# A change to a kernel

A Trainium2 kernel in raw Bass. Each change is traced through the code before it is run; then its result is given, and at the end why.

## The inputs

From the reference program:

~~~python
D_MODEL = 1024
BATCH = 1
SEQ = 256
DEPTH = 2
N_A_LAYERS = DEPTH // 2
N_B_LAYERS = DEPTH - N_A_LAYERS
LRU_WIDTH = D_MODEL
LRU_HEADS = 8
LRU_BLOCK = LRU_WIDTH // LRU_HEADS
CONV_WIDTH = 4
LRU_C = 8.0
ATTN_HEADS = 16
ATTN_HEAD_DIM = 64
ATTN_WIDTH = ATTN_HEADS * ATTN_HEAD_DIM
Q_BLOCK = 128
PEER_HEADS = 8
PEER_NKEYS = 128
PEER_EXPERTS = PEER_NKEYS * PEER_NKEYS
PEER_TOPK = 16
PEER_QDIM = 256
PEER_HALF = PEER_QDIM // 2
PEER_CHUNK = 128
PLE_DIM = 256
EPS = 1e-6
DEPTH_2 = 1
D_ATTN = D_MODEL // 2
HEAD_DIM_A = 64
N_HEADS_A = D_ATTN // HEAD_DIM_A
DILATED_PAIRS = ((128, 1), (512, 4), (2048, 16))
D_REC = D_MODEL - D_ATTN
HGRN_EXPAND = 128
N_HEADS_R = D_REC // HGRN_EXPAND
HEAD_DIM_R = D_REC // N_HEADS_R
HGRN_CHUNK = 32
D_FORGET = N_HEADS_R * HGRN_EXPAND
D_IN = 3 * D_ATTN + 2 * D_FORGET + 2 * D_REC
N_EXPERTS = 32
TOP_K = 4
D_FF = D_MODEL
SWIGLU_LIMIT = 7.0
SWIGLU_ALPHA = 1.702
MOE_BLOCK = 128
_drawn_inputs = setup_inputs
def setup_inputs(seed=0):
    out = dict(first_inputs(seed))
    for name, value in second_inputs(seed + 1).items():
        if name != "x":
            out[name + "_2"] = value
    return out
def setup_inputs(seed=0):
    import zlib
    import numpy as np
    out = dict(_drawn_inputs(seed))
    spreads = {}
    factors = {'a_b_r': 5.425,
     'a_b_i': 5.209,
     'norm_ffn': 2.799,
     'norm_ple': 4.641,
     'hgrn_lb_2': 3.028,
     'hgrn_norm_w_2': 2.674,
     'g_post_ffn_2': 3.97,
     'b_router_2': 2.669,
     'b_gu_2': 8.0,
     'b_down_2': 8.0}
    for name, (base, spread) in spreads.items():
        noise = np.random.default_rng([zlib.crc32(name.encode()), seed]).standard_normal(out[name].shape)
        drawn = base * np.exp(spread * noise) if base else spread * noise
        out[name] = __import__('jax').numpy.asarray(drawn.astype(out[name].dtype))
    for name, factor in factors.items():
        out[name] = (out[name] * factor).astype(out[name].dtype)
    return out
~~~

## The kernel

This version passes the check below. Parts that the changes do not touch are left out, as marked.

~~~python
from contextlib import ExitStack
import numpy as np
# ... lines 3 to 8 stand in the diff
ACT = mybir.ActivationFunctionType
AX = mybir.AxisListType
P = 128
T = 256
TT = T // P
D = 1024
KC = D // P
EPS = 1e-6
HEADS = 16
PH = 8
NK = 128
TOPK = 16
E2 = 32
# ... lines 22 to 28 stand in the diff
STREAM = (
    ("a_in", 4, "AA"), ("a_gates", 1, "A" * 8), ("a_out", 2, "DD"),
# ... lines 31 to 35 left out
    ("ada", 12, "DD"), ("mix_in", 7, ("AA", "AA", "AA", "DD", "AA", "AA", "DD")), ("mix_out", 2, "DD"),
    ("moe", 6, ("D", "D", "D", "DAAA", "A", "A")),
# ... lines 38 to 54 stand in the diff
        "ada0", "ada1", "ada2", "ada3", "ada4", "ada5")
# ... lines 56 to 58 left out
def constant_tables():
# ... lines 60 to 75 left out
    iota = np.tile(np.arange(32, dtype=np.float32), (P, 1))
    small = np.concatenate([np.eye(P, dtype=np.float32), np.tile(np.arange(P, dtype=np.float32), (P, 1))], 1)
    late = np.concatenate([mask, tri, one, neg, cnt, rec, reset, iota], 1)
# ... lines 79 to 85 stand in the diff
    with ExitStack() as ctx:
        def sb(name, shape, dt=F32):
            return ctx.enter_context(nc.sbuf_tensor(name, shape, dt))
        def sem(name):
# ... lines 90 to 97 stand in the diff
        vecs = sb("vecs", [P, len(VECS), 8])
        ss = sb("ss", [P, 2])
        ms = sb("ms", [P, 2])
# ... lines 101 to 114 stand in the diff
        cabf = sb("cabf", [P, 2, TOPK])
        tiny = sb("tiny", [P, 16, 8])
# ... lines 117 to 137 stand in the diff
        lru = [region(8448 + 2048 * i, KC, T) for i in range(6)]
        gate_sb = region(2048, TT, D)
# ... lines 140 to 201 left out
        sgm = region(14848, 2, 2, P)
# ... lines 203 to 209 stand in the diff
        x_loaded = sem("x_loaded")
        small_loaded = sem("small_loaded")
        var_ready, std_ready, hs_ready = sem("var_ready"), sem("std_ready"), sem("hs_ready")
        turned, xT_ready = sem("turned"), sem("xT_ready")
        pads_ready, conv_ready, spl_ready = sem("pads_ready"), sem("conv_ready"), sem("spl_ready")
        expl_ready = sem("expl_ready")
        tanh_ready, sqrt_ready, gated_ready = sem("tanh_ready"), sem("sqrt_ready"), sem("gated_ready")
# ... lines 217 to 223 stand in the diff
        o_done, o_taken = sem("o_done"), sem("o_taken")
        cond_sig, cond_ready, diag_ready, row_done, row_taken = (
            sem("cond_sig"), sem("cond_ready"), sem("diag_ready"), sem("row_done"), sem("row_taken"))
        silu_sig, silu_taken = sem("silu_sig"), sem("silu_taken")
        da_done, da_in, da_exp, da_p, da_turned, da_copied, da_o, da_taken = [sem(f"dil_{n}") for n in (
            "scores", "max", "exp", "probs", "turned", "copied", "out", "taken")]
        lb_in, lb_sig, f_ready, logf_ready, b_ready, eb_ready, kd_ready = [sem(f"rec_{n}") for n in (
            "lb_in", "lb_sig", "f", "logf", "b", "exp", "kd")]
        kdt_done, kdt_taken, am_done, am_taken, delta_done, state_ready, ro_done = [sem(f"rec_{n}") for n in (
            "kdt_done", "kdt_taken", "am_done", "am_taken", "delta_done", "state", "out")]
        moe_loaded, logits_done, gexp2_in, gexp2_out, g_ready, gT_done, gT_ready, bd_done, act_ready, sig_ready = [
            sem(f"moe_{n}") for n in ("loaded", "logits", "exp_in", "exp_out", "gates", "gates_turned", "gatesT",
                                      "bias_out", "act", "sigmoid")]
        blocks_ready, first_S, gather0_done, gather0_taken, S_ready, moe_done = [sem(f"moe_{n}") for n in (
            "blocks", "first_onehot", "gather0_done", "gather0_taken", "onehot", "done")]
        member_ready, ranks_done = sem("moe_member"), sem("moe_ranks")
        y_ready, out_stored = sem("y_ready"), sem("out_stored")
        block = ctx.enter_context(nc.Block())
# ... lines 242 to 269 stand in the diff
            load(FIRST["a_gates"], d["a_gates"], words=16 * P)
# ... lines 271 to 279 left out
            n0 = FIRST["moe"]
            w = d["moe"]
            for s in range(RING):
# ... lines 283 to 302 stand in the diff
                    pe.wait_ge(act_took if TILE_ENGINE[m - 3] == "A" else dve_took, TILE_NTH[m - 3])
            def features(stage, s, rhs, free=bank_free, extra=0, n=None):
                n = FIRST[stage] + s if n is None else n
                w = slot_in(n, extra).rearrange("p (k f) -> p k f", k=KC)
                m = ENDS[n] - 2
                for t in range(2):
                    free(m + t)
                    for f in range(2):
                        c = (2 * t + f) * P
                        for k in range(KC):
                            mm = pe.matmul(psum[:, (m + t) % 3, f * T:(f + 1) * T], w[:, k, c:c + P], rhs[:, k, :],
                                           start=(k == 0), stop=(k == KC - 1))
                    mm.then_inc(tile_done, 1)
            def tokens(stage, s, lhs, free=bank_free, extra=0, n=None):
# ... lines 317 to 319 left out
                for t in range(TT):
# ... lines 321 to 324 left out
                    mm.then_inc(tile_done, 1)
            def turn(i, src=hs):
                pe.wait_ge(hs_ready, 2 * (i + 1))
                for b in range(4):
                    for k in range(2):
                        for t in range(TT):
                            c = (2 * b + k) * P
# ... lines 332 to 337 stand in the diff
            for s in range(4):
                features("a_in", s, xT)
# ... lines 340 to 352 left out
            def peer(l, i):
                turn(i)
                pe.wait_ge(xT_ready, 4 * (i + 1) + 4 * l)
# ... lines 356 to 359 left out
                pe.wait_ge(act_took, TILE_NTH[m - 1])
                for g in range(8):
                    bank_free(m + g)
                    for f in range(4):
                        j = 4 * (g % 4) + f
# ... lines 365 to 412 stand in the diff
                for s in range(2):
                    tokens(f"ple_gate{l}", s, xT)
# ... lines 415 to 536 left out
            for c in range(7):
# ... lines 538 to 544 left out
                if c in (2, 6):
                    t = c // 4
                    pe.wait_ge(state_ready, 4 * (c + 1))
                    for a in range(REC_HEADS):
                        o = psum[:, 6 + t, a * P:(a + 1) * P]
                        pe.matmul(o, am[:, a, t, :], vr[:, t, a * P:(a + 1) * P], start=True, stop=False,
                                  skip_group_check=True)
# ... lines 552 to 606 left out
            n0, m0 = FIRST["moe"], tile0("moe")
            n = pe.value_load(blocks[0:1, 0:1], min_val=E2, max_val=2 * E2)
            with pe.Fori(0, n) as i:
                def free(m):
                    j = m - m0
                    if j < 3:
                        pe.wait_ge(act_took, i * 5 + (TILE_NTH[m + 6] - 5))
                    elif TILE_ENGINE[m - 3] == "A":
                        pe.wait_ge(act_took, i * 5 + TILE_NTH[m - 3])
# ... lines 616 to 627 stand in the diff
                        scatter(False)
# ... lines 629 to 632 left out
                mm.then_inc(tile_done, 1)
                free(m0 + 5)
                free(m0 + 6)
                for mm in gather(lambda b: (m0 + 5 + b) % 3):
# ... lines 637 to 647 stand in the diff
            spread(4)
        @block.scalar
        def _(act):
            act.dma_start(small[:], d["small"]).then_inc(small_loaded, 16)
            act.dma_start(vecs[:], d["vecs"]).then_inc(small_loaded, 16)
            def tile_in(m, plus=0):
                act.wait_ge(tile_done, plus + (m + 1))
                return psum[:, m % 3, :]
            def root(i):
                act.wait_ge(var_ready, i + 1)
# ... lines 658 to 663 stand in the diff
            m = tile0("a_in")
            for g in range(4):
                act.activation(gy[:, 2 * g:2 * g + 2, :], two(tile_in(m + g)), ACT.Gelu_apprx_tanh).then_inc(act_took, 1)
            act.wait_ge(pads_ready, 1)
            for g in range(4, 8):
                act.activation(xb[:, 2 * g - 8:2 * g - 6, 3:3 + T], two(tile_in(m + g)), ACT.Copy).then_inc(act_took, 1)
# ... lines 670 to 684 left out
            def peer(l, i):
                root(i)
                m = tile0(f"peer_q{l}")
                for g in range(8):
                    act.activation(qT[:, 2 * g:2 * g + 2, :], two(tile_in(m + g)), ACT.Copy).then_inc(act_took, 1)
                m = tile0(f"peer_keys{l}")
# ... lines 691 to 720 stand in the diff
                m = tile0(f"ple_gate{l}")
                for g in range(4):
                    act.activation(gate_sb[:, g % 2, (g // 2) * 512:(g // 2 + 1) * 512], tile_in(m + g),
                                   ACT.Sigmoid).then_inc(act_took, 1)
# ... lines 725 to 801 left out
            m = tile0("moe")
# ... lines 803 to 818 left out
        def _(dve):
            def tile_in(m, plus=0):
                dve.wait_ge(tile_done, plus + (m + 1))
                return psum[:, m % 3, :]
# ... lines 823 to 838 left out
            def gains(i, gain, gain2=None, shift=None):
                for b in range(4):
# ... lines 841 to 846 left out
                    if shift is None:
                        j.then_inc(xT_ready, 1)
                if gain2 is not None:
                    dve.drain().then_inc(xT_ready, 4)
                if shift is not None:
                    dve.drain()
# ... lines 853 to 858 stand in the diff
            dve.drain()
# ... lines 860 to 925 left out
            def peer(l, i):
# ... lines 927 to 984 stand in the diff
                    dve.tensor_reduce(sums[:, t, :], cval[:, t], AX.X, ALU.add)
# ... lines 986 to 992 left out
                dve.wait_ge(pick_turned, l + 1)
# ... lines 994 to 1007 stand in the diff
                    x = acts[:, :, bass.ds(at, 4)]
# ... lines 1009 to 1015 left out
                for g in range(60, 64):
# ... lines 1017 to 1022 stand in the diff
                        o = h[:, t, c * 512:(c + 1) * 512]
                        dve.tensor_tensor(o, o, psum[:, 4 + 2 * t + c, :], ALU.add)
                dve.drain()
            def ple(l, i):
# ... lines 1027 to 1030 left out
                dve.wait_ge(act_took, TILE_NTH[m - 1])
# ... lines 1032 to 1298 left out
            m = tile0("moe")
# ... lines 1300 to 1333 left out
        def _(pool):
# ... lines 1335 to 1346 left out
def kernel(**inputs):
# ... lines 1348 to 1361 left out
    out["peer_wq"] = np.stack([_columns(w) for w in a["peer_w_q"]])
# ... lines 1363 to 1369 stand in the diff
    out["ple_proj"] = np.ascontiguousarray(
# ... lines 1371 to 1374 left out
    out["bo"] = _columns(a["b_w_o"][0])
# ... lines 1376 to 1385 stand in the diff
    out["br"] = a["b_router_2"]
# ... lines 1387 to 1392 left out
~~~

## The check

Each version is built for the chip and then run in the instruction-level simulator with its race detector on. The run must end, and the outputs must be finite and agree with the reference within bounds. A version can fail by a data race, a semaphore race, a deadlock, NaN or inf, wrong values, a read of memory that it has not written, or a refusal by the build. The simulator fills memory that was never written with NaN and refuses most reads of bytes that still belong to an earlier tile.

## Change 1, to the kernel above

~~~diff
--- before.py
+++ after.py
@@ -3,6 +3,7 @@
 import concourse.bass as bass
 from concourse import mybir
 F32 = mybir.dt.float32
+F32R = mybir.dt.float32r
 U32 = mybir.dt.uint32
 I32 = mybir.dt.int32
 ALU = mybir.AluOpType
@@ -22,7 +23,10 @@
 DIL_HEADS = 8
 REC_HEADS = 4
 CHUNK = 32
-RING = 3
+RING = 2
+UNIT = 512
+UNITS = 8
+PARTS = 3
 SLOT = 4096
 NEG = -3.0e38
 SC = 0.125
@@ -38,17 +42,19 @@
 )
 BLOCK_TILES = 9
 def stream_plan():
-    first, ends, engine, nth = {}, [], [], []
+    first, ends, engine, nth, unit = {}, [], [], [], {}
     count = {"A": 0, "D": 0, "-": 0}
     for stage, slots, who in STREAM:
         first[stage] = len(ends)
+        if stage.startswith(("peer_u", "peer_v")):
+            unit[stage] = UNITS * 32 * len(unit)
         for s in range(slots):
             for e in (who[s] if isinstance(who, tuple) else who):
                 count[e] += 1
                 engine.append(e)
                 nth.append(count[e])
             ends.append(len(engine))
-    return first, ends, engine, nth
+    return first, ends, engine, nth, unit
 VECS = ("norm_mix0", "norm_mix1", "kv_norm", "norm_ffn0", "norm_ffn1", "norm_ple0", "norm_ple1", "final_norm",
         "conv0", "conv1", "conv2", "conv3", "conv_b", "b_r", "b_i", "lam",
         "g_pre_mix", "g_post_mix", "g_pre_ffn", "g_post_ffn", "mix_norm", "c", "lb",
@@ -79,7 +85,8 @@
     assert late.shape[1] == C_END
     return small, late
 def build(nc, d):
-    FIRST, ENDS, TILE_ENGINE, TILE_NTH = stream_plan()
+    FIRST, ENDS, TILE_ENGINE, TILE_NTH, FIRST_UNIT = stream_plan()
+    SPLIT = {FIRST[k] + s: FIRST_UNIT[k] + UNITS * s for k in FIRST_UNIT for s in range(32)}
     def tile0(stage):
         s = FIRST[stage]
         return ENDS[s - 1] if s else 0
@@ -90,8 +97,21 @@
             return ctx.enter_context(nc.semaphore(name))
         ring = sb("ring", [P, RING, SLOT])
         big = sb("big", [P, 32768])
+        def region(at, *shape):
+            n = int(np.prod(shape))
+            v = big[:, at:at + n]
+            if len(shape) == 2:
+                return v.rearrange("p (a b) -> p a b", a=shape[0])
+            if len(shape) == 3:
+                return v.rearrange("p (a b c) -> p a b c", a=shape[0], b=shape[1])
+            return v
         h = sb("h", [P, TT, D])
-        xT = sb("xT", [P, KC, T])
+        xT = region(20480, KC, T)
+        whi = sb("whi", [P, PARTS, UNIT], F32R)
+        wlo = sb("wlo", [P, PARTS, UNIT], F32R)
+        xhi = sb("xhi", [P, KC * T], F32R)
+        xlo = sb("xlo", [P, KC * T], F32R)
+        zero = sb("zero", [P, P])
         small = sb("small", [P, 2 * P])
         ident = small[:, 0:P]
         iota = small[:, P:2 * P]
@@ -101,14 +121,15 @@
         std = sb("std", [P, 2])
         rstd = sb("rstd", [P, 2])
         pick = sb("pick", [P, 3, TT, P])
-        pickT = sb("pickT", [P, 3, T])
+        scratch = sb("scratch", [P, 3 * T])
+        pickT = scratch[:].rearrange("p (a b) -> p a b", a=3)
         cval = sb("cval", [P, TT, PH, TOPK])
         sv = sb("sv", [P, 2, TOPK])
         si = sb("si", [P, 2, TOPK], U32)
         sif = sb("sif", [P, 2, TOPK])
-        keys_in = sb("keys_in", [P, 2, NK])
-        work = sb("work", [P, TOPK, TOPK])
-        cand = sb("cand", [P, TOPK, TOPK])
+        keys_in = scratch[:, 0:T].rearrange("p (a b) -> p a b", a=2)
+        work = scratch[:, T:2 * T].rearrange("p (a b) -> p a b", a=TOPK)
+        cand = scratch[:, 2 * T:3 * T].rearrange("p (a b) -> p a b", a=TOPK)
         cv = sb("cv", [P, TOPK])
         ci = sb("ci", [P, TOPK], U32)
         cab = sb("cab", [P, 2, TOPK], U32)
@@ -117,21 +138,15 @@
         psum = ctx.enter_context(nc.psum_tensor("psum", [P, 8, 512], F32))
         def V8(name):
             return vecs[:, V[name], :]
-        def region(at, *shape):
-            n = int(np.prod(shape))
-            v = big[:, at:at + n]
-            if len(shape) == 2:
-                return v.rearrange("p (a b) -> p a b", a=shape[0])
-            if len(shape) == 3:
-                return v.rearrange("p (a b c) -> p a b c", a=shape[0], b=shape[1])
-            return v
         hs = region(0, TT, D)
         acts = region(0, NK, T)
         scores = region(112 * T, TT, 16, NK)
         qT = region(96 * T, 16, T)
-        xflat = xT[:].rearrange("p a b -> p (a b)")
-        hot = xflat.rearrange("p (b r k n) -> p b r k n", b=2, r=2, k=4)
-        vstage = xflat.rearrange("p (b c) -> p b c", b=2)
+        xh3, xl3 = (v[:].rearrange("p (k t) -> p k t", k=KC) for v in (xhi, xlo))
+        hot1 = xhi[:, 0:1024].rearrange("p (b k n) -> p b k n", b=2, k=4)
+        hot2 = [v.rearrange("p (b k n) -> p b k n", b=2, k=4) for v in (xhi[:, 1024:2048], xlo[:, 0:1024])]
+        gate_hi = xlo[:, 1024:1024 + T]
+        vhi, vlo = (v[:].rearrange("p (b c) -> p b c", b=2) for v in (xhi, xlo))
         gy = region(2048, KC, T)
         xb = region(4096, KC, T + 3)
         xc = region(4096 + KC * (T + 3), KC, T)
@@ -203,7 +218,12 @@
         lin = region(15360, 2, 2, P)
         row2 = region(16384, D)
         acc = region(18432, TT, D)
-        loaded = [sem(f"slot_loaded{i}") for i in range(RING)]
+        loaded = [sem(f"half_loaded{i}") for i in range(2 * RING)]
+        half_done = sem("half_done")
+        hi_ready, lo_ready = sem("hi_ready"), sem("lo_ready")
+        part_room = sem("part_room")
+        xhi_ready, xlo_ready, vhi_ready, vlo_ready = sem("xhi_ready"), sem("xlo_ready"), sem("vhi_ready"), sem("vlo_ready")
+        hot1_ready = sem("hot1_ready")
         tile_done = sem("tile_done")
         act_took = sem("act_took")
         dve_took = sem("dve_took")
@@ -217,7 +237,7 @@
         topk_done, gexp_in, gexp_out = sem("topk_done"), sem("gexp_in"), sem("gexp_out")
         pick_ready, pick_turned, pickT_ready = sem("pick_ready"), sem("pick_turned"), sem("pickT_ready")
         hot_ready, wmat_done, gated_acts = sem("hot_ready"), sem("wmat_done"), sem("gated_acts")
-        vstage_ready, residual_ready = sem("vstage_ready"), sem("residual_ready")
+        zero_ready = sem("zero_ready")
         p_loaded, late_loaded = sem("p_loaded"), sem("late_loaded")
         z_done, zabs_ready, zlog_ready, lm_ready = sem("z_done"), sem("zabs_ready"), sem("zlog_ready"), sem("lm_ready")
         suffix_done, aexp_in, aexp_out, a_ready = sem("suffix_done"), sem("aexp_in"), sem("aexp_out"), sem("a_ready")
@@ -242,28 +262,35 @@
         @block.sync
         def _(sp):
             sp.dma_start(h[:], d["x"][0].rearrange("(a p) d -> p a d", p=P)).then_inc(x_loaded, 16)
-            def load(n, src, words=SLOT, free_at=None):
-                if n >= RING:
-                    sp.wait_ge(tile_done, ENDS[n - RING] if free_at is None else free_at)
-                sp.dma_start(ring[:, n % RING, 0:words], src).then_inc(loaded[n % RING], 16)
+            def half(n, f, src, words=SLOT):
+                at = f * words // 2
+                sp.dma_start(ring[:, n % RING, at:at + words // 2], src[:, at:at + words // 2]).then_inc(
+                    loaded[2 * (n % RING) + f], 16)
+            def load(n, src, words=SLOT):
+                b = n - RING
+                for f in range(2):
+                    if b in SPLIT:
+                        sp.wait_ge(lo_ready, SPLIT[b] + UNITS // 2 * (f + 1))
+                    elif b >= 0 and f == 0:
+                        sp.wait_ge(tile_done, ENDS[b])
+                    half(n, f, src, words)
             def plain(stage, w):
                 for s in range(w.shape[0]):
                     load(FIRST[stage] + s, w[s])
-            def long(stage, w, slots, body):
-                n0 = FIRST[stage]
+            def experts(stage, w):
+                n0, u0 = FIRST[stage], FIRST_UNIT[stage]
                 for s in range(RING):
                     load(n0 + s, w[s])
-                rolled = (slots - RING) // body * body
-                with sp.Fori(0, rolled // body) as i:
-                    for j in range(body):
-                        load(n0 + RING + j, w[i * body + (RING + j)], free_at=i * (2 * body) + ENDS[n0 + j])
-                for s in range(RING + rolled, slots):
-                    load(n0 + s, w[s])
+                with sp.Fori(0, 15) as i:
+                    for s in range(RING):
+                        for f in range(2):
+                            sp.wait_ge(lo_ready, i * (RING * UNITS) + (u0 + UNITS * s + UNITS // 2 * (f + 1)))
+                            half(n0 + s, f, w[i * RING + (s + RING)])
             def peer(l):
                 plain(f"peer_q{l}", d["peer_wq"][l])
                 load(FIRST[f"peer_keys{l}"], d["keys"][l], words=16 * NK)
-                long(f"peer_u{l}", d["peer_u"][l], 32, RING)
-                long(f"peer_v{l}", d["peer_v"][l], 32, RING)
+                experts(f"peer_u{l}", d["peer_u"][l])
+                experts(f"peer_v{l}", d["peer_v"][l])
                 plain(f"ple_gate{l}", d["ple_gate"][l])
                 load(FIRST[f"ple_proj{l}"], d["ple_proj"][l], words=2 * D)
             plain("a_in", d["a_in"])
@@ -283,20 +310,26 @@
                 load(n0 + s, w[0, s])
             sp.wait_ge(blocks_ready, 1)
             n = sp.value_load(blocks[0:1, 0:1], min_val=E2, max_val=2 * E2)
+            def turn_of(s, i, src):
+                sp.wait_ge(half_done, i * 6 + (s + 7))
+                half(n0 + s, 0, src)
+                sp.wait_ge(tile_done, i * BLOCK_TILES + ENDS[n0 + s])
+                half(n0 + s, 1, src)
             with sp.Fori(0, n - 1) as i:
-                for s in range(RING):
-                    load(n0 + RING + s, w[i % E2, RING + s], free_at=i * BLOCK_TILES + ENDS[n0 + s])
-                for s in range(RING):
-                    load(n0 + 2 * RING + s, w[(i + 1) % E2, s], free_at=i * BLOCK_TILES + ENDS[n0 + RING + s])
-            for s in range(RING):
-                load(n0 + RING + s, w[E2 - 1, RING + s], free_at=(n - 1) * BLOCK_TILES + ENDS[n0 + s])
+                for s in range(4):
+                    turn_of(s, i, w[i % E2, s + 2])
+                for s in range(4, 6):
+                    turn_of(s, i, w[(i + 1) % E2, s - 4])
+            for s in range(4):
+                turn_of(s, n - 1, w[E2 - 1, s + 2])
             sp.wait_ge(y_ready, TT)
             sp.dma_start(d["out"][0].rearrange("(a p) d -> p a d", p=P), hs).then_inc(out_stored, 16)
             sp.wait_ge(out_stored, 16)
         @block.tensor
         def _(pe):
-            def slot_in(n, extra=0):
-                pe.wait_ge(loaded[n % RING], extra + 16 * (n // RING + 1))
+            def slot_in(n, extra=0, halves=(0, 1)):
+                for f in halves:
+                    pe.wait_ge(loaded[2 * (n % RING) + f], extra + 16 * (n // RING + 1))
                 return ring[:, n % RING, :]
             def bank_free(m):
                 if m >= 3 and TILE_ENGINE[m - 3] != "-":
@@ -332,6 +365,11 @@
                             mm = pe.transpose(psum[:, 4 + b, k * T + t * P:k * T + (t + 1) * P],
                                               src[:, t, c:c + P], ident)
                     mm.then_inc(turned, 1)
+            def unit(j, plus=0):
+                pe.wait_ge(lo_ready, plus + (j + 1))
+                return whi[:, j % PARTS, :], wlo[:, j % PARTS, :]
+            pe.sem_inc(part_room, 2)
+            pe.sem_inc(half_done, 6)
             pe.wait_ge(small_loaded, 32)
             turn(0)
             pe.wait_ge(xT_ready, 4)
@@ -365,48 +403,70 @@
                         mm = pe.matmul(psum[:, (m + g) % 3, f * P:(f + 1) * P], qT[:, j, (g // 4) * P:(g // 4 + 1) * P],
                                        w[:, j * NK:(j + 1) * NK], start=True, stop=True)
                     mm.then_inc(tile_done, 1)
-                n0, m0 = FIRST[f"peer_u{l}"], tile0(f"peer_u{l}")
-                with pe.Fori(0, 10) as it:
-                    def free(m):
-                        pe.wait_ge(act_took, it * 6 + TILE_NTH[m - 3])
-                    for s in range(RING):
-                        features(None, s, xT, free=free, extra=it * 16, n=n0 + s)
-                for s in range(30, 32):
-                    features(f"peer_u{l}", s, xT)
+                m0, u0 = tile0(f"peer_u{l}"), FIRST_UNIT[f"peer_u{l}"]
+                pe.wait_ge(xlo_ready, l + 1)
+                def u_slots(slots, it=0):
+                    for s in range(slots):
+                        for t in range(2):
+                            m = m0 + 2 * s + t
+                            pe.wait_ge(act_took, it * 12 + TILE_NTH[m - 3])
+                            for f in range(2):
+                                o = psum[:, m % 3, f * T:(f + 1) * T]
+                                for c in range(2):
+                                    j = u0 + UNITS * s + 4 * t + 2 * f + c
+                                    hi, lo = unit(j, it * 48)
+                                    for k in range(4):
+                                        w = slice(k * P, (k + 1) * P)
+                                        mm = pe.matmul(o, hi[:, w], xh3[:, 4 * c + k, :], start=(c + k == 0), stop=False)
+                                        if k == 0:
+                                            mm.then_inc(part_room, 1)
+                                        pe.matmul(o, hi[:, w], xl3[:, 4 * c + k, :], start=False, stop=False)
+                                        mm = pe.matmul(o, lo[:, w], xh3[:, 4 * c + k, :], start=False,
+                                                       stop=(c == 1 and k == 3))
+                            mm.then_inc(tile_done, 1)
+                with pe.Fori(0, 5) as it:
+                    u_slots(6, it)
+                m0, u0 = m0 + 60, u0 + 240
+                u_slots(2)
                 pe.wait_ge(pick_ready, l + 1)
                 for r in range(3):
                     for t in range(TT):
                         c = (r % 2) * T + t * P
                         mm = pe.transpose(psum[:, 4 + r // 2, c:c + P], pick[:, r, t, :], ident)
                 mm.then_inc(pick_turned, 1)
-                pe.wait_ge(pickT_ready, l + 1)
                 with pe.Fori(0, 16) as it:
                     for g in range(4):
                         pe.wait_ge(hot_ready, it * 4 + (64 * l + g + 1))
                         for k in range(4):
-                            mm = pe.matmul(psum[:, 4 + g, k * P:(k + 1) * P], hot[:, g % 2, 0, k, :],
-                                           hot[:, g % 2, 1, k, :], start=True, stop=True)
+                            o = psum[:, 4 + g, k * P:(k + 1) * P]
+                            pe.matmul(o, hot1[:, g % 2, k, :], hot2[0][:, g % 2, k, :], start=True, stop=False)
+                            mm = pe.matmul(o, hot1[:, g % 2, k, :], hot2[1][:, g % 2, k, :], start=False, stop=True)
                         mm.then_inc(wmat_done, 1)
-                n0 = FIRST[f"peer_v{l}"]
-                def v_slot(s, n, at, extra=0, first=False, last=False):
-                    pe.wait_ge(vstage_ready, at)
-                    w = slot_in(n, extra)
-                    for e in range(4):
-                        for t in range(TT):
-                            for c in range(2):
-                                mm = pe.matmul(psum[:, 4 + 2 * t + c, :],
-                                               vstage[:, s % 2, e * T + t * P:e * T + (t + 1) * P],
-                                               w[:, e * D + c * 512:e * D + (c + 1) * 512],
-                                               start=first and e == 0, stop=last and e == 3, skip_group_check=True)
-                        if e % 2:
-                            mm.then_inc(tile_done, 1)
-                for s in range(2):
-                    v_slot(s, n0 + s, 32 * l + s + 1, first=(s == 0))
-                with pe.Fori(0, 4) as it:
-                    for s in range(2, 8):
-                        v_slot(s, n0 + s, it * 6 + (32 * l + s + 1), extra=it * 32)
-                for s in range(26, 32):
-                    v_slot(s, n0 + s, 32 * l + s + 1, last=(s == 31))
+                u0 = FIRST_UNIT[f"peer_v{l}"]
+                pe.wait_ge(vlo_ready, 32 * l + 1)
+                pe.wait_ge(zero_ready, 1)
+                for b in range(4):
+                    pe.matmul(psum[:, 4 + b, :], zero[:], h[:, 0, 0:512], start=True, stop=False, skip_group_check=True)
+                def v_slots(slots, s0, it=0, last=False):
+                    for s in range(slots):
+                        pe.wait_ge(vlo_ready, it * 6 + (32 * l + s0 + s + 1))
+                        for q in range(UNITS):
+                            e, c = q // 2, q % 2
+                            hi, lo = unit(u0 + UNITS * (s0 + s) + q, it * 48)
+                            for t in range(TT):
+                                x = slice(e * T + t * P, e * T + (t + 1) * P)
+                                o = psum[:, 4 + 2 * t + c, :]
+                                end = last and s == slots - 1 and e == 3
+                                mm = pe.matmul(o, vhi[:, s % 2, x], hi, start=False, stop=False, skip_group_check=True)
+                                if t == 0:
+                                    mm.then_inc(part_room, 1)
+                                pe.matmul(o, vlo[:, s % 2, x], hi, start=False, stop=False, skip_group_check=True)
+                                mm = pe.matmul(o, vhi[:, s % 2, x], lo, start=False, stop=end, skip_group_check=True)
+                            if q % 4 == 3:
+                                mm.then_inc(tile_done, 1)
+                with pe.Fori(0, 5) as it:
+                    v_slots(6, 0, it)
+                v_slots(2, 30, last=True)
             def ple(l, i):
                 turn(i)
                 pe.wait_ge(xT_ready, 4 * (i + 1) + 4 * l)
@@ -616,12 +676,15 @@
                     else:
                         pe.wait_ge(dve_took, i * 4 + TILE_NTH[m - 3])
                 for s in range(4):
-                    w = slot_in(n0 + s, i * 32).rearrange("p (k f) -> p k f", k=KC)
                     free(m0 + s)
                     for f in range(4):
+                        if f % 2 == 0:
+                            w = slot_in(n0 + s, i * 48, (f // 2,)).rearrange("p (g k f) -> p g k f", g=4, k=KC)
                         for k in range(KC):
-                            mm = pe.matmul(psum[:, (m0 + s) % 3, f * P:(f + 1) * P], w[:, k, f * P:(f + 1) * P],
+                            mm = pe.matmul(psum[:, (m0 + s) % 3, f * P:(f + 1) * P], w[:, f, k, :],
                                            xgT[:, k, :], start=(k == 0), stop=(k == KC - 1))
+                        if f == 1:
+                            mm.then_inc(half_done, 1)
                     mm.then_inc(tile_done, 1)
                     if s == 0:
                         pe.wait_ge(act_took, i * 5 + (TILE_NTH[m0 + 8] - 5))
@@ -637,11 +700,14 @@
                     mm.then_inc(tile_done, 1)
                 pe.wait_ge(act_ready, i * 4 + 4)
                 for s in range(4, 6):
-                    w = slot_in(n0 + s, i * 32).rearrange("p (k f) -> p k f", k=KC)
                     m = m0 + 3 + s
                     free(m)
                     for k in range(KC):
+                        if k % 4 == 0:
+                            w = slot_in(n0 + s, i * 48, (k // 4,)).rearrange("p (k f) -> p k f", k=KC)
                         mm = pe.matmul(psum[:, m % 3, :], actT[:, k, :], w[:, k, :], start=(k == 0), stop=(k == KC - 1))
+                        if k == 3:
+                            mm.then_inc(half_done, 1)
                     mm.then_inc(tile_done, 1)
             pe.wait_ge(act_took, n * 5 + (TILE_NTH[m0 + 8] - 5))
             scatter(True).then_inc(moe_done, 1)
@@ -658,6 +724,13 @@
                 act.activation(std[:], ms[:], ACT.Sqrt).then_inc(std_ready, 1)
             def two(x):
                 return x.rearrange("p (a b) -> p a b", a=2)
+            def high(j, n, f, it=None):
+                plus, extra = (0, 0) if it is None else (it * 48, it * 48)
+                if f % 4 == 0:
+                    act.wait_ge(loaded[2 * (n % RING) + f // 4], extra + 16 * (n // RING + 1))
+                act.wait_ge(part_room, plus + (j + 1))
+                act.activation(whi[:, j % PARTS, :], ring[:, n % RING, f * UNIT:(f + 1) * UNIT],
+                               ACT.Copy).then_inc(hi_ready, 1)
             act.wait_ge(spl_ready, 1)
             act.activation(tiny[:, 1, :], tiny[:, 0, :], ACT.Exp, scale=-1.0).then_inc(expl_ready, 1)
             root(0)
@@ -691,30 +764,51 @@
                 for g in range(8):
                     act.activation(scores[:, g // 4, 4 * (g % 4):4 * (g % 4) + 4, :],
                                    tile_in(m + g).rearrange("p (a b) -> p a b", a=4), ACT.Copy).then_inc(act_took, 1)
-                m = tile0(f"peer_u{l}")
+                act.wait_ge(xT_ready, 4 * (i + 1) + 4 * l)
+                act.activation(xhi[:], xT.rearrange("p a b -> p (a b)"), ACT.Copy).then_inc(xhi_ready, 1)
+                m, n0, u0 = tile0(f"peer_u{l}"), FIRST[f"peer_u{l}"], FIRST_UNIT[f"peer_u{l}"]
                 flat = acts.rearrange("p a b -> p (a b)")
-                with act.Fori(0, 9) as it:
-                    for g in range(6):
-                        act.activation(flat[:, bass.ds(it * (6 * 512) + g * 512, 512)], tile_in(m + g, it * 6),
-                                       ACT.Gelu_apprx_tanh).then_inc(act_took, 1)
-                for g in range(54, 64):
-                    if g == 56:
-                        act.wait_ge(topk_done, l + 1)
-                    act.activation(flat[:, g * 512:(g + 1) * 512], tile_in(m + g),
-                                   ACT.Gelu_apprx_tanh).then_inc(act_took, 1)
+                for j in range(PARTS):
+                    high(u0 + j, n0, j)
+                def u_slots(slots, s0, it=None):
+                    for s in range(s0, s0 + slots):
+                        for q in range(UNITS):
+                            j = UNITS * s + q + PARTS
+                            if j < 256 + PARTS - 1:
+                                high(u0 + j, n0 + j // UNITS, j % UNITS, it)
+                            if q % 4 == 3:
+                                g = 2 * s + q // 4
+                                at = g * 512 if it is None else it * (12 * 512) + g * 512
+                                x = tile_in(m + g, 0 if it is None else it * 12)
+                                act.activation(flat[:, bass.ds(at, 512)], x, ACT.Gelu_apprx_tanh).then_inc(act_took, 1)
+                with act.Fori(0, 4) as it:
+                    u_slots(6, 0, it)
+                act.wait_ge(topk_done, l + 1)
+                u_slots(8, 24)
                 act.wait_ge(gexp_in, l + 1)
                 act.activation(cval[:], cval[:], ACT.Exp).then_inc(gexp_out, 1)
+                act.wait_ge(pickT_ready, 2 * l + 1)
+                act.activation(gate_hi, scratch[:, 2 * T:3 * T], ACT.Copy).then_inc(pickT_ready, 1)
                 act.wait_ge(gated_acts, 64 * (l + 1))
-                mv = tile0(f"peer_v{l}")
-                for s in range(2):
-                    act.activation(vstage[:, s, :], flat[:, s * D:(s + 1) * D], ACT.Copy).then_inc(vstage_ready, 1)
+                n0, u0 = FIRST[f"peer_v{l}"], FIRST_UNIT[f"peer_v{l}"]
+                def stage(b, at):
+                    act.activation(vhi[:, b, :], flat[:, bass.ds(at, D)], ACT.Copy).then_inc(vhi_ready, 1)
+                def v_slots(slots, s0, it=None):
+                    for s in range(s0, s0 + slots):
+                        for q in range(UNITS):
+                            j = UNITS * s + q + PARTS
+                            if j < 256:
+                                high(u0 + j, n0 + j // UNITS, j % UNITS, it)
+                            if q == 1 and s < 31:
+                                stage((s + 1) % 2, (s + 1) * D if it is None else it * (6 * D) + (s + 1) * D)
+                stage(0, 0)
+                high(u0 + PARTS - 1, n0, PARTS - 1)
                 with act.Fori(0, 5) as it:
-                    for s in range(2, 8):
-                        act.wait_ge(tile_done, it * 12 + (mv + 2 * (s - 2) + 2))
-                        act.activation(vstage[:, s % 2, :], flat[:, bass.ds(it * (6 * D) + s * D, D)],
-                                       ACT.Copy).then_inc(vstage_ready, 1)
+                    v_slots(6, 0, it)
+                v_slots(2, 30)
             def ple(l, i):
-                act.wait_ge(vstage_ready, 32 * (l + 1))
+                act.wait_ge(vhi_ready, 32 * (l + 1))
+                act.wait_ge(vlo_ready, 32 * (l + 1))
                 act.dma_start(pT, d["pT"][l]).then_inc(p_loaded, 16)
                 act.dma_start(late, d["late"]).then_inc(late_loaded, 16)
                 root(i)
@@ -853,6 +947,11 @@
                     for b in range(4):
                         o = xT[:, 2 * b:2 * b + 2, :]
                         dve.tensor_tensor(o, o, wide(shift[:, 2 * b:2 * b + 2], T), ALU.add).then_inc(xT_ready, 1)
+            def low(j, n, f, it=None):
+                dve.wait_ge(hi_ready, (0 if it is None else it * 48) + (j + 1))
+                dve.tensor_tensor(wlo[:, j % PARTS, :], ring[:, n % RING, f * UNIT:(f + 1) * UNIT],
+                                  whi[:, j % PARTS, :].bitcast(F32), ALU.subtract).then_inc(lo_ready, 1)
+            dve.memset(zero[:], 0.0).then_inc(zero_ready, 1)
             dve.wait_ge(small_loaded, 32)
             nl, t0, e1, s1, s2, pl = (tiny[:, i, :] for i in (2, 0, 1, 3, 4, 5))
             dve.tensor_scalar(nl, V8("lam"), -1.0, None, ALU.mult)
@@ -927,58 +1026,90 @@
                 scales(i, h)
                 scaled()
                 gains(i, V8(f"norm_ffn{l}"))
+                dve.wait_ge(xhi_ready, l + 1)
+                dve.tensor_tensor(xlo[:], xT.rearrange("p a b -> p (a b)"), xhi[:].bitcast(F32),
+                                  ALU.subtract).then_inc(xlo_ready, 1)
                 dve.wait_ge(act_took, TILE_NTH[tile0(f"peer_keys{l}") + 7])
                 sflat = scores.rearrange("p a b c -> p (a b c)")
                 cvflat = cval[:].rearrange("p a b c -> p (a b c)")
                 pflat = [pick[:, r].rearrange("p a b -> p (a b)") for r in range(3)]
                 iota16 = iota[:, 0:TOPK]
-                wflat, cflat = work[:].rearrange("p a b -> p (a b)"), cand[:].rearrange("p a b -> p (a b)")
-                def best16(vals, idx, src, scratch):
+                wflat, cflat = work.rearrange("p a b -> p (a b)"), cand.rearrange("p a b -> p (a b)")
+                def best16(vals, idx, src, spare):
                     dve.max(vals[:, 0:8], src)
                     dve.drain()
+                    yield 1
                     dve.max_index(idx[:, 0:8], vals[:, 0:8], src)
-                    dve.match_replace(out=scratch, in_to_replace=vals[:, 0:8], in_values=src, imm_value=NEG)
-                    dve.drain()
-                    dve.max(vals[:, 8:16], scratch)
-                    dve.drain()
-                    dve.max_index(idx[:, 8:16], vals[:, 8:16], scratch)
-                with dve.Fori(0, TT * PH) as it:
-                    dve.tensor_copy(keys_in[:].rearrange("p a b -> p (a b)"), sflat[:, bass.ds(it * 256, 256)])
-                    dve.drain()
+                    dve.match_replace(out=spare, in_to_replace=vals[:, 0:8], in_values=src, imm_value=NEG)
+                    dve.drain()
+                    yield 1
+                    dve.max(vals[:, 8:16], spare)
+                    dve.drain()
+                    dve.max_index(idx[:, 8:16], vals[:, 8:16], spare)
+                def topk(at):
+                    dve.tensor_copy(keys_in.rearrange("p a b -> p (a b)"), sflat[:, bass.ds(at(256), 256)])
+                    dve.drain()
+                    yield 1
                     for half in range(2):
-                        best16(sv[:, half, :], si[:, half, :], keys_in[:, half, :], wflat[:, half * P:(half + 1) * P])
-                    dve.drain()
+                        yield from best16(sv[:, half, :], si[:, half, :], keys_in[:, half, :], wflat[:, half * P:(half + 1) * P])
+                    dve.drain()
+                    yield 1
                     dve.tensor_copy(sif[:], si[:])
-                    dve.tensor_tensor(cand[:], sv[:, 0, :].unsqueeze(2).to_broadcast([P, TOPK, TOPK]),
+                    dve.tensor_tensor(cand, sv[:, 0, :].unsqueeze(2).to_broadcast([P, TOPK, TOPK]),
                                       sv[:, 1, :].unsqueeze(1).to_broadcast([P, TOPK, TOPK]), ALU.add)
                     dve.drain()
-                    best16(cv, ci, cflat, wflat)
-                    dve.drain()
-                    dve.tensor_copy(cvflat[:, bass.ds(it * TOPK, TOPK)], cv[:])
+                    yield 1
+                    yield from best16(cv, ci, cflat, wflat)
+                    dve.drain()
+                    yield 1
+                    dve.tensor_copy(cvflat[:, bass.ds(at(TOPK), TOPK)], cv[:])
                     dve.tensor_single_scalar(cab[:, 0, :], ci[:], 4, ALU.logical_shift_right)
                     dve.tensor_single_scalar(cab[:, 1, :], ci[:], 15, ALU.bitwise_and)
                     dve.drain()
+                    yield 1
                     dve.tensor_copy(cabf[:], cab[:])
                     dve.drain()
+                    yield 1
                     for half in range(2):
                         w = work if half else cand
-                        dve.tensor_tensor(w[:], iota16.unsqueeze(1).to_broadcast([P, TOPK, TOPK]),
+                        dve.tensor_tensor(w, iota16.unsqueeze(1).to_broadcast([P, TOPK, TOPK]),
                                           cabf[:, half, :].unsqueeze(2).to_broadcast([P, TOPK, TOPK]), ALU.is_equal)
                     dve.drain()
+                    yield 1
                     for half in range(2):
                         w = work if half else cand
-                        dve.tensor_tensor(w[:], w[:], sif[:, half, :].unsqueeze(1).to_broadcast([P, TOPK, TOPK]),
+                        dve.tensor_tensor(w, w, sif[:, half, :].unsqueeze(1).to_broadcast([P, TOPK, TOPK]),
                                           ALU.mult)
                     dve.drain()
+                    yield 1
                     for half in range(2):
                         w = work if half else cand
-                        dve.tensor_reduce(pflat[half][:, bass.ds(it * TOPK, TOPK)], w[:], AX.X, ALU.add)
-                    dve.drain()
-                for t in range(TT):
-                    dve.tensor_tensor(pick[:, 2, t].rearrange("p (a b) -> p a b", a=PH), cval[:, t],
-                                      cval[:, t, :, 0:1].to_broadcast([P, PH, TOPK]), ALU.subtract)
+                        dve.tensor_reduce(pflat[half][:, bass.ds(at(TOPK), TOPK)], w, AX.X, ALU.add)
+                    dve.drain()
+                    yield 1
+                def topk_end():
+                    for t in range(TT):
+                        dve.tensor_tensor(pick[:, 2, t].rearrange("p (a b) -> p a b", a=PH), cval[:, t],
+                                          cval[:, t, :, 0:1].to_broadcast([P, PH, TOPK]), ALU.subtract)
+                    dve.drain()
+                    dve.tensor_copy(cval[:].rearrange("p a b c -> p (a b c)"), pflat[2]).then_inc(gexp_in, 1)
+                n0, u0 = FIRST[f"peer_u{l}"], FIRST_UNIT[f"peer_u{l}"]
+                for j in range(PARTS):
+                    low(u0 + j, n0, j)
+                with dve.Fori(0, 4) as it:
+                    for r in range(4):
+                        steps = topk(lambda n: it * (4 * n) + r * n)
+                        for q in range(12):
+                            j = 12 * r + q + PARTS
+                            low(u0 + j, n0 + j // UNITS, j % UNITS, it)
+                            for _ in range(2 if q < 11 else 99):
+                                if next(steps, 0) == 0:
+                                    break
                 dve.drain().then_inc(topk_done, 1)
-                dve.tensor_copy(cval[:].rearrange("p a b c -> p (a b c)"), pflat[2]).then_inc(gexp_in, 1)
+                for j in range(192 + PARTS, 256 + PARTS - 1):
+                    if j == 192 + 8:
+                        topk_end()
+                    low(u0 + j, n0 + j // UNITS, j % UNITS)
                 dve.wait_ge(gexp_out, l + 1)
                 sums = tiny[:, 7:9, :]
                 for t in range(TT):
@@ -994,14 +1125,18 @@
                 dve.tensor_copy(pickT[:, 0:2, :], two(psum[:, 4, :]))
                 dve.tensor_copy(pickT[:, 2, :], psum[:, 5, 0:T])
                 dve.drain().then_inc(pickT_ready, 1)
+                dve.wait_ge(pickT_ready, 2 * l + 2)
+                dve.tensor_tensor(pickT[:, 2, :], pickT[:, 2, :], gate_hi.bitcast(F32), ALU.subtract)
+                dve.drain().then_inc(hot1_ready, 1)
                 dve.wait_ge(act_took, TILE_NTH[tile0(f"peer_v{l}") - 1])
                 dve.wait_ge(tile_done, tile0(f"peer_v{l}"))
-                kflat = pickT[:].rearrange("p a b -> p (a b)")
+                kflat = scratch
                 def one_hot(g, at):
                     for k in range(4):
-                        dve.tensor_scalar(hot[:, g % 2, 0, k, :], iota, kflat[:, bass.ds(at + k, 1)], None, ALU.is_equal)
-                        i = dve.tensor_scalar(hot[:, g % 2, 1, k, :], iota, kflat[:, bass.ds(at + (T + k), 1)],
-                                              kflat[:, bass.ds(at + (2 * T + k), 1)], ALU.is_equal, ALU.mult)
+                        dve.tensor_scalar(hot1[:, g % 2, k, :], iota, kflat[:, bass.ds(at + k, 1)], None, ALU.is_equal)
+                        for part, gates in ((0, gate_hi.bitcast(F32)), (1, kflat[:, 2 * T:3 * T])):
+                            i = dve.tensor_scalar(hot2[part][:, g % 2, k, :], iota, kflat[:, bass.ds(at + (T + k), 1)],
+                                                  gates[:, bass.ds(at + k, 1)], ALU.is_equal, ALU.mult)
                     i.then_inc(hot_ready, 1)
                 def gate(g, at, n):
                     dve.wait_ge(wmat_done, n)
@@ -1017,6 +1152,28 @@
                     if g < 63:
                         one_hot(g + 1, 4 * (g + 1))
                     gate(g, 4 * g, 64 * l + g + 1)
+                n0, u0 = FIRST[f"peer_v{l}"], FIRST_UNIT[f"peer_v{l}"]
+                aflat = acts.rearrange("p a b -> p (a b)")
+                def stage(s, at, plus=0):
+                    dve.wait_ge(vhi_ready, plus + (32 * l + s + 1))
+                    dve.tensor_tensor(vlo[:, s % 2, :], aflat[:, bass.ds(at, D)], vhi[:, s % 2, :].bitcast(F32),
+                                      ALU.subtract).then_inc(vlo_ready, 1)
+                def v_slots(slots, s0, it=None):
+                    for s in range(s0, s0 + slots):
+                        for q in range(UNITS):
+                            j = UNITS * s + q + PARTS
+                            if j < 256:
+                                low(u0 + j, n0 + j // UNITS, j % UNITS, it)
+                            if q == 3 and s < 31:
+                                if it is None:
+                                    stage(s + 1, (s + 1) * D)
+                                else:
+                                    stage(s + 1, it * (6 * D) + (s + 1) * D, it * 6)
+                stage(0, 0)
+                low(u0 + PARTS - 1, n0, PARTS - 1)
+                with dve.Fori(0, 5) as it:
+                    v_slots(6, 0, it)
+                v_slots(2, 30)
                 dve.wait_ge(tile_done, ENDS[FIRST[f"peer_v{l}"] + 31])
                 for t in range(TT):
                     for c in range(2):
@@ -1363,7 +1520,7 @@
     out["keys"] = np.ascontiguousarray(
         a["peer_sub_keys"].reshape(2, 16, NK, P).transpose(0, 3, 1, 2)).reshape(2, P, 16 * NK)
     out["peer_u"] = np.ascontiguousarray(
-        a["peer_u"].reshape(2, P, 32, 4, KC, P).transpose(0, 2, 5, 4, 3, 1)).reshape(2, 32, P, SLOT)
+        a["peer_u"].reshape(2, P, 32, 4, KC, P).transpose(0, 2, 5, 3, 4, 1)).reshape(2, 32, P, SLOT)
     out["peer_v"] = np.ascontiguousarray(
         a["peer_v"].reshape(2, P, 32, SLOT).transpose(0, 2, 1, 3))
     out["ple_gate"] = np.stack([_columns(w) for w in a["ple_w_gate"]])
@@ -1376,10 +1533,10 @@
     out["ada"] = _columns(a["w_ada_2"][0])
     out["mix_in"] = _columns(a["w_in_2"][0])
     out["mix_out"] = _columns(a["w_out_2"][0])
-    moe = np.empty((E2, 6, P, KC, 512), np.float32)
-    moe[:, 0:4] = a["w_gu_2"][0].reshape(E2, KC, P, 2, 4, 256).transpose(0, 4, 2, 1, 3, 5).reshape(E2, 4, P, KC, 512)
-    moe[:, 4:6] = a["w_down_2"][0].reshape(E2, KC, P, 2, 512).transpose(0, 3, 2, 1, 4)
-    out["moe"] = moe.reshape(E2, 6, P, SLOT)
+    moe = np.empty((E2, 6, P, SLOT), np.float32)
+    moe[:, 0:4] = a["w_gu_2"][0].reshape(E2, KC, P, 2, 4, 2, P).transpose(0, 4, 2, 3, 5, 1, 6).reshape(E2, 4, P, SLOT)
+    moe[:, 4:6] = a["w_down_2"][0].reshape(E2, KC, P, 2, 512).transpose(0, 3, 2, 1, 4).reshape(E2, 2, P, SLOT)
+    out["moe"] = moe
     out["bgu"] = np.ascontiguousarray(a["b_gu_2"][0].reshape(E2, 16, P).transpose(2, 0, 1))
     out["bdn"] = a["b_down_2"][0]
     out["wr"] = np.ascontiguousarray(a["w_router_2"][0].reshape(KC, P, E2).transpose(1, 0, 2))
~~~

### Trace

1. The hunks in order.
- F32R is added; RING goes 3→2, with UNIT 512, UNITS 8, PARTS 3.
- `stream_plan` numbers units per peer_u/peer_v stage.
- xT moves into `big` at 20480; whi, wlo, xhi, xlo and zero are new.
- pickT, keys_in, work and cand share `scratch`; hot and vstage move to xhi/xlo.
- Semaphores become per half slot, plus hi/lo_ready, part_room, half_done and others.
- SP loads half slots.
- PE gets three-product u and v loops and a two-product hot matmul.
- The moe loop releases halves.
- ACT makes high parts, DVE makes low parts, and top-k becomes a generator.
- Host layouts of peer_u and moe change.

2. Space, in bytes per partition: ring 32768, big 131072, h 8192 = 172032; whi+wlo 12288 → 184320; xhi+xlo 16384 → 200704; zero 512, small 1024 → 202240; vecs 29 names 928, four statistics 32 → 203200; pick 3072, scratch 3072 → 209344; cval 1024, sv/si/sif 384, cv/ci 128, cab/cabf 256, tiny 512 → 211648. The Trainium skill's SBUF page gives about 208 KiB usable. It fits with more than 1,000 left, on the printed allocations.

3. Unit numbers: `UNITS * 32 * len(unit)` gives 0, 256, 512, 768 in stream order. The highs started in u for j=256, 257 use n0+32, v's first slot. 48 % 3 = 0, so `j % PARTS` stays valid across a trip.

4. Is whi overwritten while PE reads it? `high` for unit j waits `part_room >= j+1`. PE adds 2 at the start, then 1 on each unit's first matmul. Value j+1 means unit j-2's first matmul finished, so unit j-3 is complete, since matmuls complete in order. j=2 waits for 3: unit 0's first matmul. wlo follows through hi_ready, and DVE's read of whi j-3 preceded PE's lo_ready wait. Closed, also at 255→256.

5. Does u start? DVE writes xlo after xhi_ready, waits for the keys tiles, then low(0), low(1). PE takes xlo_ready and unit 0, releasing high(2). ACT before gelu of tile g issues high 8s+q+3, needing unit 8s+q+1, the first of tile g+1; PE needs only tile g-2 taken. No cycle.

6. topk_done: ACT waits after four trips of 48. Its last high is 144+50=194. DVE's last loop low is also 144+36+11+3=194. DVE therefore reaches `topk_done` without a later high. Tiles 0..47 fill acts to 24576; scores start at 28672 and stay intact. xT, 20480..22528, is overwritten by tile 40, after both xhi and xlo were made.

7. Generator: yields are 1+4+1+1+2+1+1+1+1+1+1=15, and 11×2 plus 99 advances exhaust it. Each yield follows a drain; only wlo work falls between. Four trips × four rounds = 16. `topk_end` at j=200 precedes gexp_in, and ACT waits for that only after its u loop.

8. Ring: SP waits `lo_ready` for u0+8s+4 before half 0 and +8 before half 1 of the slot two later. The low reads after the high, so both readers are finished. 15×2+2=32 slots. Loaded counts rise 16 per slot per half semaphore; six slots of one trip are three per parity, 48, as `it * 48` states. A new DMA on a half starts after the old one was consumed, so one DMA is in flight per semaphore. v's first slots and ple_gate find their predecessor in SPLIT.

9. u mathematics: the new peer_u order in a slot is [4][KC][P]. Unit 4t+2f+c holds block 2t+f, k 4c..4c+3, matching `xh3[:, 4*c+k]`. The group for f=0 stops before f=1 starts in that bank, so clearing the bits costs nothing. Products hi·hi, hi·lo, lo·hi leave only a tiny term out.

10. pickT_ready has two incrementers. DVE makes 2l+1, ACT waits and makes 2l+2, DVE waits for that before subtracting in place. Strictly alternating, so no ambiguous wait. PE lost its pickT_ready wait, but it reads only hot, under hot_ready, whose producer follows. hot1_ready has no waiter shown; harmless. gate_hi sits in xlo 1024..1280, hot2 low in 0..1024; PE's reads of xlo ended with tile 63, taken by ACT earlier.

11. v start: ACT waits gated_acts 64(l+1), writes vhi 0; DVE makes vlo 0; PE then zero-starts banks 4..7. `h[:, 0, 0:512]` is finite, written before the peer stage, and DVE changes it only after the last v tile. zero_ready covers the memset. The zero matmul covers 128 partitions × 512 columns, so later start=False adds, by the has_written rule of the Trainium skill's PSUM page. DVE's last read of those banks precedes gated_acts.

12. vhi reuse: at slot s, q=1, high 8s+4 has waited for unit 8s+2, so slot s-1 is finished; buffer (s+1)%2 is free. DVE writes vlo after that vhi_ready. Counts: 1 + 30 + 1 = 32 per layer. At it=4, s=5 the offset is 30·D; slot 30 stages 31·D. `ple` waits for both counts before the DMAs over acts.

13. moe: new columns [gu][2][KC][P] make f=2·gu+sub, the old order. Half 0 holds f 0,1; for down it holds k 0..3. half_done starts at 6; block 0 slot 0 makes 7, what `turn_of(0, 0)` asks. Slot 5 of block i makes 6i+12, and `i * 6 + (5+7)` matches. Half 1 waits tile_done at the slot's end; slot 3's four tiles need only slot 3. The last block loads four slots, so nothing is missing.

14. xT against other regions: acc ends at exactly 20480; lru[5] is 18688..20736 and overlaps xT by 256 words. Its first write lies in left-out lines. The printed lines show xT used for a_in, before the gates, and rewritten for the peer norm. The regions of late, pT and the second block's tensors are also left out; no overlap is shown.

15. Operand check: F32R matmul operands are all written as F32R by ACT or DVE, and DVE reads them bitcast to F32. Matmul output is at most 512 columns, one bank. No engine touches a memory it may not.

16. Nothing printed fails. The riskiest new access is the three-deep whi/wlo buffer, closed by `act.wait_ge(part_room, plus + (j + 1))` with PE's `mm.then_inc(part_room, 1)`. The remaining doubt is xT's new home beside unseen regions. The forecast is a pass.

Verdict before the run: it passes the check (chance of passing: 77 in 100).

### Result

The version passed the check.

## Why change 1 passed

A near version deadlocked:

~~~text
DeadlockException: Deadlock detected!
simulate(): machine quiescent with 26 timeline(s) still parked — deadlock:
  core 0 I-12637: parked on SemWait { wait: SyncWait { sync_type: semaphore, id: 120, ant_name: Some("hs_ready"), wait_mode: sem_ge_imm, wait_value: Some(18), wait_reg: None }, receive_overhead_ns: 8 }
  core 0 I-12664: parked on SemWait { wait: SyncWait { sync_type: semaphore, id: 106, ant_name: Some("lo_ready"), wait_mode: sem_ge_reg, wait_value: None, wait_reg: Some("SP_tmp_155") }, receive_overhead_ns: 0 }
[cut]
~~~

From that version to this one:

~~~diff
--- before.py
+++ after.py
@@ -312,5 +312,5 @@
             n = sp.value_load(blocks[0:1, 0:1], min_val=E2, max_val=2 * E2)
             def turn_of(s, i, src):
-                sp.wait_ge(half_done, i * 6 + (s + 1))
+                sp.wait_ge(half_done, i * 6 + (s + 7))
                 half(n0 + s, 0, src)
                 sp.wait_ge(tile_done, i * BLOCK_TILES + ENDS[n0 + s])
@@ -370,4 +370,5 @@
                 return whi[:, j % PARTS, :], wlo[:, j % PARTS, :]
             pe.sem_inc(part_room, 2)
+            pe.sem_inc(half_done, 6)
             pe.wait_ge(small_loaded, 32)
             turn(0)
@@ -774,5 +775,6 @@
                         for q in range(UNITS):
                             j = UNITS * s + q + PARTS
-                            high(u0 + j, n0 + j // UNITS, j % UNITS, it)
+                            if j < 256 + PARTS - 1:
+                                high(u0 + j, n0 + j // UNITS, j % UNITS, it)
                             if q % 4 == 3:
                                 g = 2 * s + q // 4
@@ -801,4 +803,5 @@
                                 stage((s + 1) % 2, (s + 1) * D if it is None else it * (6 * D) + (s + 1) * D)
                 stage(0, 0)
+                high(u0 + PARTS - 1, n0, PARTS - 1)
                 with act.Fori(0, 5) as it:
                     v_slots(6, 0, it)
@@ -1104,5 +1107,5 @@
                                     break
                 dve.drain().then_inc(topk_done, 1)
-                for j in range(192 + PARTS, 256 + PARTS):
+                for j in range(192 + PARTS, 256 + PARTS - 1):
                     if j == 192 + 8:
                         topk_end()
@@ -1168,4 +1171,5 @@
                                     stage(s + 1, it * (6 * D) + (s + 1) * D, it * 6)
                 stage(0, 0)
+                low(u0 + PARTS - 1, n0, PARTS - 1)
                 with dve.Fori(0, 5) as it:
                     v_slots(6, 0, it)
~~~

The easiest place to break is the hand-over from u to v. `high` waits `part_room` at least j+1, and PE supplies 2 plus one per started unit. In layer 0, `if j < 256 + PARTS - 1:` makes 257 the last high inside u. It needs 258, which unit 255's first matmul gives. `high(u0 + PARTS - 1, n0, PARTS - 1)` makes unit 258 only after `stage(0, 0)`, when PE can reach v.

The near version also issued high 258 in ACT's last u slot (slot 31, in the unrolled `u_slots(8, 24)`), before gelu of tile 63. It needs 259, hence the first matmul of unit 256, v's first. PE reaches that only after `pick_ready` and `vlo_ready`. These need DVE and ACT to go on, but DVE's low 258 waits for that high and ACT stands in it. The rule comes from the code.

`lo_ready` then stops at 258, while SP's v loop first wants 256+4 = 260 through a register. That fits the `SP_tmp_155` line. The wait for `hs_ready` 18 is likely an engine waiting for a later stage; the cut message names neither that engine nor the cycle. The `half_done` edit raises the start and every wait by 6, so it frees nothing.

On a chip. No chip run of this version is shown, and a pass in the simulator leaves that open.

The trace in hindsight. The forecast was right. Step 4 supplies the deciding count, unit j needing unit j-2's first matmul, and step 3 names 256 and 257 as the highs begun in u. Step 5 tests the start of u for a cycle; the end, where the near version stopped, is not tested for deadlock, and step 16 names buffer reuse as the main risk. Step 6 is false in "is overwritten by tile 40": that tile covers 20480..20992, and tiles 40 to 43 together cover xT. Steps 11 (DVE's last bank read) and 13 (slot 3's tiles) lean partly on left-out lines. The pass settles, for the simulator, the doubts of step 14 about unseen regions and of step 2 about unseen allocations.

To carry over. When a software pipeline runs ahead across two stages, compute for the last item prefetched which consumer step frees its buffer. Check that this step does not itself need the prefetching engine to leave the first stage.
